# A change to a kernel

A Trainium2 kernel in Tile. Each change is traced through the code before it is run; then its result is given, and at the end why.

## The inputs

From the reference program:

~~~python
D_MODEL = 1024
BATCH = 1
SEQ = 256
DEPTH = 2
CHUNK = 64
Q_BLOCK = 128
HEAD_DIM = 64
H_SPARSE = 8
H_FOX = 8
H_IDX = 8
D_IDX = 64
TOPK_MAX = 256
ROPE_THETA = 500000.0
ROT_DIM = HEAD_DIM // 4
ROT_DIM_IDX = D_IDX // 4
D_FF = 2816
CONV_W = 3
N_BRANCH = 2
EPS = 1e-6
NEG_INF = -1e30
W_SPARSE = H_SPARSE * HEAD_DIM
W_FOX = H_FOX * HEAD_DIM
IN_SPLITS = (W_SPARSE, HEAD_DIM, HEAD_DIM, H_IDX * D_IDX, D_IDX, H_IDX,
             W_FOX, W_FOX, W_FOX, H_FOX, N_BRANCH * D_MODEL)
N_IN = W_SPARSE + 2 * HEAD_DIM + H_IDX * D_IDX + D_IDX + H_IDX + 3 * W_FOX + H_FOX + N_BRANCH * D_MODEL
N_BRANCH_2 = 5
BRANCH_W = D_MODEL // 4
HG_HEADS = 4
HG_DK = BRANCH_W // HG_HEADS
HG_CHUNK = 64
CONF_K = 31
SC_K = 3
AT_HEADS = 4
AT_KV_HEADS = 2
AT_HD = BRANCH_W // AT_HEADS
AT_BLOCK = 128
AT_WINDOW = 128
REL_BUCKETS = 32
REL_MAX_DIST = 128
MEM_LEN = 256
MEM_HEADS = 4
MEM_HD = BRANCH_W // MEM_HEADS
IN_WIDTH = sum(IN_COLS)
F32 = jnp.float32
_drawn_inputs = setup_inputs
def setup_inputs(seed=0):
    out = dict(first_inputs(seed))
    for name, value in second_inputs(seed + 1).items():
        if name != "x":
            out[name + "_2"] = value
    return out
def setup_inputs(seed=0):
    import zlib
    import numpy as np
    out = dict(_drawn_inputs(seed))
    spreads = {}
    factors = {'conf_dw_b_2': 10.362,
     'conf_ln_b_2': 18.98,
     'attn_sink_2': 39.475,
     'mem_norm_2': 8.0,
     'hg_lb_logits_2': 7.636,
     'hg_onorm_2': 4.532,
     'conf_ln_g_2': 7.125,
     'rel_bias_2': 4.856}
    for name, (base, spread) in spreads.items():
        noise = np.random.default_rng([zlib.crc32(name.encode()), seed]).standard_normal(out[name].shape)
        drawn = base * np.exp(spread * noise) if base else spread * noise
        out[name] = jnp.asarray(drawn.astype(out[name].dtype))
    for name, factor in factors.items():
        out[name] = (out[name] * factor).astype(out[name].dtype)
    return out
~~~

## The kernel

This version passes the check below. Parts that the changes do not touch are left out, as marked.

~~~python
import math
from contextlib import ExitStack
import numpy as np
import concourse.bass as bass
import concourse.tile as tile
from concourse import mybir
F32 = mybir.dt.float32
F32R = mybir.dt.float32r
BF = mybir.dt.bfloat16
I32 = mybir.dt.int32
U8 = mybir.dt.uint8
AF = mybir.ActivationFunctionType
OP = mybir.AluOpType
AX = mybir.AxisListType
P = 128
T = 256
KD = 8
HP = 300
# ... lines 19 to 27 left out
PACE_D = 3
EPS = 1e-6
# ... lines 30 to 49 left out
    def add(self, name, a):
        a = np.asarray(a)
        self.off[name] = self.n
        self.parts.append(a)
        self.n += a.shape[1]
# ... lines 55 to 94 left out
def host_arrays(inp):
# ... lines 96 to 123 left out
    hp = np.concatenate([np.arange(h * 64, h * 64 + 64) for h in (0, 2, 1, 3)])
    w2 = []
# ... lines 126 to 136 left out
        w2.append(_both(np.concatenate([d[n] for n in W2_ORDER], axis=1), 1024))
# ... lines 138 to 195 left out
def _param_offsets():
    c = _param_cols({k: np.zeros(s, np.float32) for k, s in _Shape.SHAPES.items()})
    return c.off, c.n
class Stream:
    RAW = 3
    SLOTS = 3
    def __init__(self, nc, pool):
        self.nc, self.pool = nc, pool
        self.items = []
        self.raw = {}
        self.hl = {}
# ... lines 207 to 211 left out
        self.nw_done = 0
    def add(self, ap):
        self.items.append(("w", ap, None))
        return len(self.items) - 1
# ... lines 216 to 223 stand in the diff
        return len(self.items) - 1
    def _dma(self):
        while self.dma_i < len(self.items) and self.dma_i < self.piece[0] + self.ahead:
            kind, ap, what = self.items[self.dma_i]
            if kind == "n":
                r = self.pool2.tile([P, 2048], F32, name="plain", bufs=2)
            elif kind == "g" and what[1]:
                r = self.pool2.tile([P, 2048], F32, name=what[1], bufs=5)
            else:
                r = self.pool.tile([P, 2048], F32, name="raw", bufs=self.RAW)
# ... lines 234 to 236 left out
    def _emit(self):
        i, j = self.piece
        if i >= len(self.items):
            return False
# ... lines 241 to 246 stand in the diff
        if kind in "wm" and j == 0:
# ... lines 248 to 266 stand in the diff
        self._dma()
        return True
    def pace(self, n=2):
        for _ in range(n):
            if not self._emit():
                break
    def need(self, i):
        while self.piece[0] <= i:
            assert self._emit(), f"stream item {i} is needed too early"
    def get(self, i):
        self.need(i)
# ... lines 278 to 284 stand in the diff
    PO, npc = _param_offsets()
    DB = dbg if dbg is not None else {}
    cst = es.enter_context(tc.tile_pool(name="cst", bufs=1))
    wp = es.enter_context(tc.tile_pool(name="wp", bufs=1))
    xp = es.enter_context(tc.tile_pool(name="xp", bufs=1))
    sm = es.enter_context(tc.tile_pool(name="sm", bufs=2))
    pp = es.enter_context(tc.tile_pool(name="pp", bufs=8, space=bass.MemoryType.PSUM))
    act, dve, pe = nc.scalar, nc.vector, nc.tensor
    def bank(name="ps"):
        return pp.tile([P, 512], F32, name=name, tag="ps")
    def dump(name, ap):
        if name in DB:
            nc.gpsimd.dma_start(DB[name], ap)
# ... lines 298 to 300 left out
    gm = tc.tile_pool(name="gm", bufs=1)
    gmp = gm.__enter__()
# ... lines 303 to 317 left out
    def pc(name, j=0, n=1):
        return pcol[:, PO[name] + j:PO[name] + j + n]
    mhalf = cst.tile([P, 8], F32, name="mhalf")
# ... lines 321 to 331 left out
    ws = Stream(nc, wp)
# ... lines 333 to 335 left out
    def gemv(l, it, tag=None):
        def fn(r, j):
            col = modc[l][:, 2 * it + j:2 * it + j + 1]
            v = r[:, j * 1024:(j + 1) * 1024]
            dve.scalar_tensor_tensor(v, v, 1.0, cb_box[0], op0=OP.mult, op1=OP.mult, accum_out=col)
# ... lines 341 to 348 left out
    def small_tables():
# ... lines 350 to 374 left out
        dump("cs16", cs16)
        dump("sn16", sn16)
    small_tables()
    S = {}
# ... lines 379 to 382 left out
    def stream_block1(l):
        order = []
        for i in W1_ORDER:
            order.append((("w1", l, i), a["w1"][l, i]))
        for i in range(4):
# ... lines 388 to 398 stand in the diff
        assert not todo
        assert not todo
        order = [(("wup", l, 0), a["wup"][l, 0]), (("wup", l, 1), a["wup"][l, 1]),
                 (("wup", l, 2), a["wup"][l, 2])]
        for i in range(3, NPAIR):
            order.append((("wup", l, i), a["wup"][l, i]))
            if i % 2 == 1:
                order.append((("wdn", l, (i - 3) // 2), a["wdn"][l, (i - 3) // 2]))
        order.append((("wdn", l, 10), a["wdn"][l, 10]))
        assert len(order) == 33
        todo = list(gffn[l])
        for n, (key, ap) in enumerate(order):
            S[key] = ws.add(ap)
# ... lines 412 to 422 stand in the diff
        for n in BR_ORDER:
            for i in range(4):
                S["wgate", l, n, i] = ws.add(a["wgate"][l, n, i])
                if i == 0:
                    S["wbr", l, n] = ws.add(a["wbr"][l, n])
        for i in range(4):
            S["wo2", l, i] = ws.add(a["wo2"][l, i])
# ... lines 430 to 438 stand in the diff
        pe.matmul(o, al, bh, start=False, stop=stop, skip_group_check=True)
    def split(h, lo, src):
        act.activation(h, src, AF.Copy)
        dve.tensor_tensor(lo, src, h.bitcast(F32), op=OP.subtract)
    def rstd(ss, n, scale, name, add=None):
        v = sm.tile([P, n], F32, name=name + "v")
        y = sm.tile([P, n], F32, name=name + "y")
        if add is None:
            dve.tensor_scalar(v, ss, scale, EPS, op0=OP.mult, op1=OP.add)
        else:
            dve.scalar_tensor_tensor(v, ss, scale, add, op0=OP.mult, op1=OP.add)
        nc.gpsimd.tensor_tensor(y, v, mhalf[:, 0:n], op=OP.pow)
        return y
    def bcast_tok(dst, y, c0=0):
        for t in range(2):
            pe.matmul(dst[:, t * P:(t + 1) * P], y[:, c0 + t:c0 + t + 1].to_broadcast([P, P]),
                      ident, start=(t == 0), stop=(t == 1), skip_group_check=True)
    class Stats:
        def __init__(self):
            self.ps = None
            self.first = True
            self.acc = None
        def add(self, sq, stop, w=None):
            n = 1 if w is None else 2
            if self.ps is None:
                self.ps = bank("st")
            for t in range(2):
                pe.matmul(self.ps[:, n * t:n * t + n], sq[:, t * P:(t + 1) * P], ones[:, 0:1] if w is None else w,
                          start=self.first, stop=stop, skip_group_check=True)
                self.first = False
        def square(self, src, k, scale=None, w=None, gather=0):
            q = sm.tile([P, T], F32, name="sq", bufs=3)
            self.last = act.activation(q, src, AF.Square, **({} if scale is None else {"scale": scale}))
            if k < gather:
                if k == 0:
                    self.acc = sm.tile([P, T], F32, name="sqa", bufs=1)
                    self.head = q
                else:
                    dve.tensor_tensor(self.acc, self.head if k == 1 else self.acc, q, op=OP.add)
            else:
# ... lines 479 to 509 stand in the diff
        if form == "B":
            s = slice(i * P, (i + 1) * P)
            mm3(o, wh[:, k, s], wl[:, k, s], xh[:, k, :], xl[:, k, :], start, k == nk - 1)
        else:
            s = slice(i * P, (i + 1) * P)
            mm3(o, xh[:, k, s], xl[:, k, s], wh[:, k, :], wl[:, k, :], start, k == nk - 1)
    def views(key, nk=KD):
        wh, wl = ws.get(S[key])
        return (wh.rearrange("p (k c) -> p k c", k=nk), wl.rearrange("p (k c) -> p k c", k=nk))
    def half_steps(key, form, xs, evac):
        def half(i):
            def f():
                b = bank("mm")
                w = views(key)
                for k in range(KD):
                    grp_k(b[:, 0:T], form, w, xs, i, k, KD, k == 0)
                if i == 1:
                    ws.done(S[key])
# ... lines 528 to 531 left out
    def chunk_steps(key, form, xs, evac, pace=2):
        box = {}
        def half(i):
            def f():
                if i == 0:
                    box["ps"] = bank("mm").rearrange("p (i c) -> p i c", i=2)
                    box["w"] = views(key)
                for k in range(KD):
                    grp_k(box["ps"][:, i, :], form, box["w"], xs, i, k, KD, i == 0 and k == 0)
                if i == 1:
                    ws.done(S[key])
                    evac(box["ps"])
                ws.pace(pace)
            return f
        return [half(0), half(1)]
    late = []
    def chunk5(keys, xs, evac, t_first=False):
        box = {}
        def part(q, t):
            def f():
                if q == 0:
                    box[t] = bank("mm")
                wh, wl = views(keys[q], 4)
                ts = slice(t * P, (t + 1) * P)
                for k in range(4):
                    j = 4 * q + k
                    mm3(box[t], xs[0][:, j, ts], xs[1][:, j, ts], wh[:, k, :], wl[:, k, :], j == 0, j == 7)
                if t == 1:
                    ws.done(S[keys[q]])
                while late:
                    late.pop(0)()
                if q == 1:
                    evac(t, box[t])
                ws.pace()
            return f
        return [part(q, t) for t in range(2) for q in range(2)] if t_first else [
            part(q, t) for q in range(2) for t in range(2)]
    def kmajor5(keys, xs, evac):
        w = [views(k, 4) for k in keys]
        ps = [bank("mm") for _ in range(2)]
        for k in range(KD):
            for t in range(2):
                wh, wl = w[k // 4]
                ts = slice(t * P, (t + 1) * P)
                mm3(ps[t], xs[0][:, k, ts], xs[1][:, k, ts], wh[:, k % 4, :], wl[:, k % 4, :], k == 0, k == KD - 1)
        for t in range(2):
            ws.done(S[keys[t]])
            evac(t, ps[t])
            ws.pace()
    def kmajor(keys, forms, xs, evacs):
        w = [views(k) for k in keys]
        ps = [bank("mm").rearrange("p (i c) -> p i c", i=2) for _ in keys]
# ... lines 584 to 587 left out
        for n, key in enumerate(keys):
# ... lines 589 to 592 left out
    def run(steps, active, hps, per=1):
# ... lines 594 to 611 left out
    def softmax_T(pool, t, nk, logits, pT, sink=None, from_sbuf=False):
# ... lines 613 to 617 left out
        for j in range(2):
            b = bank("lg").rearrange("p (i c) -> p i c", i=2)
            bs.append(b)
            src = logits(j, b)
# ... lines 622 to 651 left out
        for kt in range(nk // P):
# ... lines 653 to 657 left out
            else:
                act.activation(pT[:, kt], b, AF.Copy)
        yield
    km = [cst.tile([P, 2, T], F32, name=f"km{l}") for l in range(2)]
    vm = [cst.tile([P, 2, T], F32, name=f"vm{l}") for l in range(2)]
    fg2 = cst.tile([P, KD, 2], F32, name="fg2")
    dve.memset(fg2[:, :, 0], 1.0)
    dve.tensor_tensor(fg2[:, :, 1], pc("fing", 0, 8), pc("fing", 0, 8), op=OP.mult)
    cb_box.append(cbp)
    hh = xp.tile([P, KD, T], F32R, name="hh")
    hl = xp.tile([P, KD, T], F32R, name="hl")
    H = (hh, hl)
    def norm_rs(st):
        y = rstd(st.ps[:, 0:2], 2, 1.0 / 1024, "rs")
# ... lines 672 to 686 stand in the diff
    ws.pace(1)
    nc.sync.dma_start(x, a["xt"])
    ws.ahead = 8
    ws.pace(3)
    xst = Stats()
    for k in range(KD):
        xst.square(x[:, k, :], k, gather=KD - 1)
    h0 = sp.tile([P, KD, T], F32, name="h0")
    rb0 = norm_rs(xst)
    for k in range(0, KD, 2):
        dve.tensor_tensor(h0[:, k:k + 2, :], x[:, k:k + 2, :], rb0[:, None, :].to_broadcast([P, 2, T]), op=OP.mult)
    A1 = sm.tile([P, KD], F32, name="A1")
    sh1 = sm.tile([P, KD], F32, name="msh")
    for k in range(0, KD, 2):
        ks = slice(k, k + 2)
        ws.need(g_items[0, k // 2])
        dve.tensor_tensor(A1[:, ks], modc[0][:, 8 + k:10 + k], pc("mod_b0", 8 + k, 2), op=OP.add)
        dve.scalar_tensor_tensor(A1[:, ks], A1[:, ks], 1.0, pc("n1g0", k, 2), op0=OP.add, op1=OP.mult)
        dve.tensor_tensor(sh1[:, ks], modc[0][:, ks], pc("mod_b0", k, 2), op=OP.add)
        for i in (k, k + 1):
            act.activation(h0[:, i, :], h0[:, i, :], AF.Identity, bias=sh1[:, i:i + 1], scale=A1[:, i:i + 1])
    for k in range(SPL):
        split(hh[:, k::SPL, :], hl[:, k::SPL, :], h0[:, k::SPL, :])
# ... lines 710 to 741 stand in the diff
        w = ws.get(S["w1", 0, k // 4])
        for t in range(2):
            pe.matmul(ps0[t], h0[:, k, t * P:(t + 1) * P], w[:, k % 4 * 512:(k % 4 + 1) * 512],
                      start=(k == 0), stop=(k == KD - 1), skip_group_check=True)
    for n in range(2):
        del ws.hl[S["w1", 0, n]]
    st_pool.__exit__(None, None, None)
    def lower_bounds():
        lbc = sm.tile([P, 8], F32, name="lbc")
        lmx = sm.tile([P, 4], F32, name="lmx")
        dve.tensor_tensor(lmx, pc("lb0", 0, 4), pc("lb1", 0, 4), op=OP.max)
        for l in range(2):
            dve.tensor_tensor(lbc[:, 4 * l:4 * l + 4], pc(f"lb{l}", 0, 4), lmx, op=OP.subtract)
# ... lines 755 to 796 left out
    def mixer(l):
        b1 = tc.tile_pool(name="b1", bufs=1)
        bp = b1.__enter__()
        at = tc.tile_pool(name="at", bufs=1)
# ... lines 801 to 845 left out
        def sparse():
# ... lines 847 to 850 left out
            for t in range(2):
# ... lines 852 to 874 left out
                for r in range(8):
                    src = sc if r == 0 else wk
# ... lines 877 to 956 left out
        def ev_to(dst, scale=1.0):
# ... lines 958 to 964 left out
        steps = []
# ... lines 966 to 997 left out
        def split_a():
# ... lines 999 to 1001 left out
            for q in "hl":
                t = ap_.tile([P, 2, 10, 64], F32R, name="oa" + q, tag="tk", bufs=2)
                oa.append(t.rearrange("p a b c -> p (a b c)")[:, 0:1024].rearrange("p (k t) -> p k t", k=4))
            for k in range(4):
                split(oa[0][:, k, :], oa[1][:, k, :], oab[0][:, k, :])
        steps.append(split_a)
        for q in range(2):
            for f in range(2):
                steps.append(branch(0, q, f, oa, lambda c: None))
        run(steps, active, HPS_M[l])
        for k in range(4):
            split(hh[:, k, :], hl[:, k, :], oab[1][:, k, :])
# ... lines 1014 to 1019 stand in the diff
        def merge(c):
            m = mg.tile([P, 2, T], F32, name="m", bufs=3)
            dve.tensor_tensor(m, gate[0][c], gate[1][c], op=OP.add)
            split(mh[:, 2 * c:2 * c + 2, :], ml[:, 2 * c:2 * c + 2, :], m)
# ... lines 1024 to 1026 left out
        dump(f"mh{l}", mh.bitcast(F32))
        g1 = mod_part(l, 2, "mg1")
        g1h = sm.tile([P, KD], F32, name="g1h")
        dve.tensor_scalar(g1h, g1, 0.5, None, op0=OP.mult)
        st = Stats()
        def ev_half(c):
            def f(i, ps):
                k = 2 * c + i
                with tc.high_priority(HP):
                    dve.scalar_tensor_tensor(x[:, k, :], ps, g1h[:, k:k + 1], x[:, k, :], op0=OP.mult, op1=OP.add)
                    st.square(x[:, k, :], k, gather=KD - 1)
            return f
        def ev_out(c):
            def f(ps):
                for i in range(2):
                    ev_half(c)(i, ps[:, i, :])
# ... lines 1043 to 1057 stand in the diff
            nc.scalar.dma_start(cb_box[0], row_bcast(a["c"], 1024))
        sc2 = mod_part(l, 4, "msc")
# ... lines 1060 to 1066 stand in the diff
                      skip_group_check=True)
        Z = {}
        def ev_up(j):
            def f(ps):
                o = fp.tile([P, 2, T], F32, name="cv", bufs=3)
                for i in range(2):
                    c = i * NPAIR + j
                    act.activation(o[:, i, :], ps[:, i, :], AF.Identity, bias=pc(f"cb{l}", c), scale=pc(f"cw{l}_2", c))
                for i in range(2):
                    c = i * NPAIR + j
                    dve.scalar_tensor_tensor(o[:, i, 1:T], ps[:, i, 0:T - 1], pc(f"cw{l}_1", c), o[:, i, 1:T],
                                             op0=OP.mult, op1=OP.add)
                    dve.scalar_tensor_tensor(o[:, i, 2:T], ps[:, i, 0:T - 2], pc(f"cw{l}_0", c), o[:, i, 2:T],
                                             op0=OP.mult, op1=OP.add)
                s = fp.tile([P, T], F32, name="si", bufs=3)
# ... lines 1082 to 1088 left out
        def down(i):
            def f():
                wh, wl = views(("wdn", l, i), 2)
                zh, zl = Z.pop(i)
                for n in range(KD):
                    for k in range(2):
                        mm3(acc[n // 2][:, n % 2, :], wh[:, k, n * P:(n + 1) * P], wl[:, k, n * P:(n + 1) * P],
                            zh[:, k, :], zl[:, k, :], False, i == 10 and k == 1)
                ws.done(S["wdn", l, i])
                if i < 10:
                    ws.pace(PACE_D)
            return f
        steps = []
        kmajor([("wup", l, 0), ("wup", l, 1)], "BB", H, [ev_up(0), ev_up(1)])
        active = []
        if l == 0:
            bb = tc.tile_pool(name="bb", bufs=1)
            pb = position_bias(bb.__enter__())
            next(pb)
        steps += chunk_steps(("wup", l, 2), "B", H, ev_up(2))
        for j in range(3, NPAIR):
            steps += chunk_steps(("wup", l, j), "B", H, ev_up(j))
            if j % 2 == 1:
# ... lines 1112 to 1140 stand in the diff
        if l == 1:
            gm.__exit__(None, None, None)
            b2c = tc.tile_pool(name="b2c", bufs=1)
            cp = b2c.__enter__()
            hgc = cp.tile([P, 2, 9, P], F32R, name="hgc")
            hgm = cp.tile([P, 7, P], U8, name="hgm")
            bias = [cp.tile([P, 4, T], F32, name=f"bias{t}") for t in range(2)]
            ld = tc.tile_pool(name="ld", bufs=1)
            lp = ld.__enter__()
            for t in range(2):
                nc.scalar.dma_start(bias[t], bass.AP(tensor=scr.tensor, offset=scr.offset + 255 - P * t,
                                                     ap=[[511, P], [P * 512, 4], [1, T]]))
            hgf = lp.tile([P, 2, 9, P], F32, name="hgf")
            nc.scalar.dma_start(hgf, a["hgc"])
            act.activation(hgc, hgf, AF.Copy)
            hgmf = lp.tile([P, 7, P], F32, name="hgmf")
# ... lines 1157 to 1165 stand in the diff
    dump("bias0", bias[0])
# ... lines 1167 to 1191 stand in the diff
        aq = bp.tile([P, 2, T], F32, name="aq")
        mq = bp.tile([P, 2, T], F32, name="mq")
        aktk = bp.tile([P, 2, P], F32, name="aktk")
        av = bp.tile([P, 2, P], F32, name="av")
# ... lines 1196 to 1199 left out
        hgp = tc.tile_pool(name="hg", bufs=1)
        hp = hgp.__enter__()
        fs = hp.tile([P, 2, 2, T], F32, name="fs", tag="hgA", bufs=3)
# ... lines 1203 to 1212 stand in the diff
                dve.scalar_tensor_tensor(sz[n], sz[n], 1.0, ps, op0=OP.add, op1=OP.mult)
                if n == "s":
                    dve.scalar_tensor_tensor(sz[n], sz[n], 0.5, sc, op0=OP.mult, op1=OP.mult)
# ... lines 1216 to 1224 stand in the diff
            dve.memset(u[:, :, 0:15], 0.0)
            dve.memset(u[:, :, T + 15:T + 30], 0.0)
            dve.scalar_tensor_tensor(u[:, :, 15:T + 15], t, 1.0, ca, op0=OP.add, op1=OP.mult)
            active.append(conv())
        def ev_sv(ps):
# ... lines 1230 to 1232 left out
            for ft in range(2):
                dve.tensor_scalar(sc[:, ft, :], cv[:, ft, 0:T], pc(f"scw{l}", ft), None, op0=OP.mult)
                for k in (1, 2):
                    dve.scalar_tensor_tensor(sc[:, ft, :], cv[:, ft, k:k + T], pc(f"scw{l}", 2 * k + ft),
# ... lines 1237 to 1239 left out
        def hgrn():
            lbo = sm.tile([P, 4], F32, name="lbo")
# ... lines 1242 to 1253 left out
            kk = hp.tile([P, 2, 2, T], F32, name="kk", tag="hgA", bufs=3)
            dve.tensor_scalar(kk, fs, -1.0, 1.0, op0=OP.mult, op1=OP.add)
            dve.tensor_scalar(fs, fs, 2.0 ** -63, None, op0=OP.max)
            act.activation(fs, fs, AF.Ln)
            gh = hp.tile([P, 2, 2, T], F32R, name="gh", tag="hgA", bufs=3)
            act.activation(gh, fs, AF.Copy)
            yield
            kT = [hp.tile([P, 2, T], F32, name=f"kT{d}") for d in range(2)]
            for d in range(2):
                b = bank("tr").rearrange("p (f c) -> p f c", f=2)
# ... lines 1264 to 1266 left out
                act.activation(kT[d], b, AF.Copy)
            gl_ = hp.tile([P, 2, 2, T], F32R, name="gl", tag="hgA", bufs=3)
            dve.tensor_tensor(gl_, fs, gh.bitcast(F32), op=OP.subtract)
            ks = hp.tile([P, 2, T], F32, name="ks", tag="QK", bufs=4)
# ... lines 1271 to 1277 stand in the diff
                    t = 1 - s if cross else s
                    for ft in range(2):
                        for par in range(2):
                            r = slice(64 * par, 64 * par + 64)
                            pe.matmul(b[par][:, 2 * s + ft, :], kt[r, ft, s * P:(s + 1) * P],
                                      qt[r, ft, t * P:(t + 1) * P], start=True, stop=True, skip_group_check=True)
                return b
            for par, b in enumerate(scores(ks, hq, False)):
# ... lines 1286 to 1292 stand in the diff
                        for t in range(2):
                            o = b[:, t * T:(t + 1) * T]
                            if grp < 3:
                                cols = [hgc[:, d, 2 * grp:2 * grp + 2, :]]
                            elif t == 0:
# ... lines 1298 to 1303 left out
                        act.activation(E[:, d, :, ft, :, :].rearrange("p l t c -> p t l c"),
                                       b.rearrange("p (t l c) -> p t l c", t=2, l=2), AF.Exp)
                yield
                for li in range(2):
                    lev = 2 * grp + li
                    h = HG_LEVELS[lev]
                    Q = hp.tile([P, 2, T], F32, name="Q", tag="QK", bufs=4)
# ... lines 1311 to 1315 left out
                    def ev(d):
                        return E[:, d, li].rearrange("p f t c -> p (f t c)")
# ... lines 1318 to 1348 left out
            rb = bank("rb").rearrange("p (f c) -> p f c", f=2)
# ... lines 1350 to 1362 left out
        H2 = (hh, hl)
# ... lines 1364 to 1425 left out
        def conformer(pool):
# ... lines 1427 to 1435 left out
            st = Stats()
            for ft in range(2):
                st.add(q[:, ft, :], ft == 1)
            y = rstd(st.ps[:, 0:2], 2, 1.0 / 256, "rs")
            yield
            rb = bank("rb")
            bcast_tok(rb[:, 0:T], y)
            for ft in range(2):
                dve.scalar_tensor_tensor(c[:, ft, :], c[:, ft, :], pc(f"lng{l}", ft), rb[:, 0:T], op0=OP.mult,
                                         op1=OP.mult)
                dve.tensor_scalar(c[:, ft, :], c[:, ft, :], pc(f"lnb{l}", ft), None, op0=OP.add)
            act.activation(q, c, AF.Tanh, scale=0.5)
# ... lines 1448 to 1450 left out
            dump(f"yc{l}", sz["c"])
            yield
        keys = {n: ("w2", l, i) for n, i in W2I.items()}
        evs = {"hq": ("B", ev_to(hq)), "aq": ("B", ev_to(aq, 0.125)), "mq": ("B", ev_to(mq, 0.125)),
# ... lines 1455 to 1463 stand in the diff
            steps += chunk_steps(keys[n], evs[n][0], H2, evs[n][1])
        run(steps, active, HPS_W[l], R_HG[l])
        dve.scalar_tensor_tensor(sz["h"], sz["h"], 0.5, hg_box[0], op0=OP.mult, op1=OP.mult)
        dump(f"yh{l}", sz["h"])
        hgp.__exit__(None, None, None)
        ap2 = tc.tile_pool(name="at2", bufs=1)
        ap_ = ap2.__enter__()
        m = ap_.tile([P, 2, 1024], F32, name="m")
        ap3 = tc.tile_pool(name="at3", bufs=1)
        ap3_ = ap3.__enter__()
# ... lines 1474 to 1482 left out
        def branch_steps(pos, n):
            box = {}
            def begin():
                if n in (3, 4):
# ... lines 1487 to 1492 stand in the diff
                    mp_ = mp.__enter__()
                    mm_box.extend([mp, mp_.tile([P, KD, T], F32R, name="mh"), mp_.tile([P, KD, T], F32R, name="ml")])
                    gb = mp_.tile([P, 1024], F32, name="gb")
                    nc.scalar.dma_start(gb, row_bcast(a["npost"][l:l + 1], 1024))
                    xt = x_tok
                    if l == 0:
                        xt = mp_.tile([P, 2, 1024], F32, name="xt")
                        for t in range(2):
                            for q in range(2):
                                b = bank("tr")
                                for j in range(4):
                                    pe.transpose(b[:, j * P:(j + 1) * P], x[:, 4 * q + j, t * P:(t + 1) * P], ident)
                                act.activation(xt[:, t, q * 512:(q + 1) * 512], b, AF.Copy)
# ... lines 1506 to 1510 left out
            def after(i):
                def f(t, ps):
# ... lines 1513 to 1520 left out
                    mm = m[:, t, s]
# ... lines 1522 to 1526 left out
                    if pos == 4:
                        def turn():
                            mh, ml = mm_box[1:3]
# ... lines 1530 to 1548 left out
        steps = []
        for pos, n in enumerate(BR_ORDER):
# ... lines 1551 to 1553 left out
        mp, mh, ml, xt, gb = mm_box
        rt = m
        ss = sm.tile([P, 2, 2], F32, name="sso", bufs=1)
# ... lines 1557 to 1559 left out
        def ev_t(c, t, ps):
# ... lines 1561 to 1566 left out
            with tc.high_priority(HP):
                dve.tensor_tensor(s2[:, 0, t:t + 1], ss[:, t, 0:1], ss[:, t, 1:2], op=OP.add)
                y = rstd(s2[:, 0, t:t + 1], 1, 1.0 / 1024, "ro")
                for h, hs in enumerate(halves):
                    o = rt if l == 1 else x_tok
                    dve.scalar_tensor_tensor(o[:, t, hs], rt[:, t, hs], y, xt[:, t, hs], op0=OP.mult, op1=OP.add)
                    if l == 1:
                        nc.sync.dma_start(out[t, :, hs], o[:, t, hs])
                    else:
                        act.activation(rt[:, t, hs], o[:, t, hs], AF.Square, accum_out=sx[:, t, h:h + 1])
                if l == 0:
                    dve.tensor_tensor(s2[:, 1, t:t + 1], sx[:, t, 0:1], sx[:, t, 1:2], op=OP.add)
                    y = rstd(s2[:, 1, t:t + 1], 1, 1.0 / 1024, "rp")
                    for hs in halves:
                        act.activation(rt[:, t, hs], x_tok[:, t, hs], AF.Copy, scale=y)
        for c in range(2):
            for s in chunk5([("wo2", l, 2 * c), ("wo2", l, 2 * c + 1)], (mh, ml), lambda t, ps, c=c: ev_t(c, t, ps),
# ... lines 1584 to 1590 stand in the diff
                    for k in range(KD):
                        pe.transpose(bs[k // 2][:, k % 2, t * P:(t + 1) * P], rt[:, t, k * P:(k + 1) * P], ident)
                for k in range(KD):
                    g, b = pc("npre1", k), bs[k // 2][:, k % 2, :]
                    act.activation(hh[:, k, :], b, AF.Copy, scale=g)
                    dve.scalar_tensor_tensor(hl[:, k, :], b, g, hh[:, k, :].bitcast(F32), op0=OP.mult, op1=OP.subtract)
        mp.__exit__(None, None, None)
        ap2.__exit__(None, None, None)
        lpool.__exit__(None, None, None)
    for l in range(2):
        layer2(l, st)
        if stop == f"b2{l}":
            break
    b2c.__exit__(None, None, None)
    es.close()
def _launch_args(nc, arrays):
    return {k: nc.dram_tensor("in_" + k, v.shape, mybir.dt.from_np(v.dtype), kind="ExternalInput").ap()
            for k, v in arrays.items()}
# ... lines 1609 to 1619 left out
~~~

## The check

Each version is built for the chip and then run in the instruction-level simulator with its race detector on. The run must end, and the outputs must be finite and agree with the reference within bounds. A version can fail by a data race, a semaphore race, a deadlock, NaN or inf, wrong values, a read of memory that it has not written, or a refusal by the build. The simulator fills memory that was never written with NaN and refuses most reads of bytes that still belong to an earlier tile. Tile gives a tile its slot at its first write; tiles of one tag take their slots in the order in which the code first writes them, while other ready work may be reordered; a deadlock over slots is found when the kernel is built.

## Change 1, to the kernel above

~~~diff
--- before.py
+++ after.py
@@ -216,8 +216,8 @@
     def add_n(self, ap):
         self.items.append(("n", ap, None))
         return len(self.items) - 1
-    def add_m(self, ap, fn):
-        self.items.append(("m", ap, fn))
+    def add_m(self, ap, fn, home=None):
+        self.items.append(("m" if home is None else "h", ap, (fn, home)))
         return len(self.items) - 1
     def add_g(self, ap, fn, tag=None):
         self.items.append(("g", ap, (fn, tag)))
@@ -241,6 +241,8 @@
         kind, _, fn = self.items[i]
         if kind in "wm" and j == 0 and self.nw_started - self.nw_done >= self.SLOTS:
             return False
+        if kind == "h" and not fn[1]:
+            return False
         self._dma()
         r = self.raw[i]
         nc = self.nc
@@ -248,19 +250,21 @@
             self.nw_started += 1
             self.hl[i] = (self.pool.tile([P, 2048], F32R, name="wh", bufs=self.SLOTS),
                           self.pool.tile([P, 2048], F32R, name="wl", bufs=self.SLOTS))
+        if kind == "h" and j == 0:
+            self.hl[i] = tuple(fn[1][0].tile([P, 2048], F32R, name="mem" + q) for q in "hl")
         if kind == "w":
             h, lo = self.hl[i]
             s = slice(j * 1024, (j + 1) * 1024)
             nc.scalar.activation(h[:, s], r[:, s], AF.Copy)
             nc.vector.tensor_tensor(lo[:, s], r[:, s], h[:, s].bitcast(F32), op=OP.subtract)
-        elif kind == "m":
-            fn(r, *self.hl[i], j)
+        elif kind in "mh":
+            fn[0](r, *self.hl[i], j)
         elif kind == "g":
             fn[0](r, j)
         else:
             self.hl[i] = r
         j += 1
-        if j == {"w": 2, "g": 2, "n": 1, "m": 4}[kind]:
+        if j == {"w": 2, "g": 2, "n": 1, "m": 4, "h": 4}[kind]:
             del self.raw[i]
             i, j = i + 1, 0
         self.piece = (i, j)
@@ -278,7 +282,7 @@
         return self.hl[i]
     def done(self, i):
         del self.hl[i]
-        self.nw_done += 1
+        self.nw_done += self.items[i][0] != "h"
 def build(tc, a, out, dbg=None, stop=None):
     nc = tc.nc
     es = ExitStack()
@@ -388,11 +392,16 @@
             order.append((("wab", l, i), a["wab"][l, i]))
         for i in range(4):
             order.append((("wo1", l, i), a["wo1"][l, i]))
+        if l == 0:
+            order += [(("mem", 0), None), (("wmem", 0), a["wmem"][0, 0])]
         todo = list(gl[l])
         for n, (key, ap) in enumerate(order):
             if l == 0 and n < 3:
                 for it in START_G[n]:
                     gemv(0, it, "gst")
+            if key[0] == "mem":
+                stream_mem(0)
+                continue
             S[key] = ws.add_n(ap) if l == 0 and n < 2 else ws.add(ap)
             if n >= G_FROM[l] and todo:
                 gemv(*todo.pop(0))
@@ -412,11 +421,10 @@
             if n >= GF_FROM[l] and n % 2 == 0 and todo:
                 gemv(*todo.pop(0))
         assert not todo
-    def stream_mem(l):
-        S["mem", l] = ws.add_m(a["memt"].rearrange("p k t -> p (k t)"),
-                               lambda r, h, lo, j: mem_split(l, r, h, lo, j))
-        for i in range(2):
-            S["wmem", l, i] = ws.add(a["wmem"][l, i])
+    homes = [[], []]
+    def stream_mem(n):
+        S["mem", n] = ws.add_m(a["memt"].rearrange("p k t -> p (k t)"),
+                               lambda r, h, lo, j: mem_split(n, r, h, lo, j), homes[n] if n < 2 else None)
     def stream_block2(l):
         for i in range(17):
             S["w2", l, i] = ws.add(a["w2"][l, i])
@@ -430,9 +438,14 @@
     BR_ORDER = (2, 0, 3, 4, 1)
     for l in range(2):
         stream_block1(l)
-    for l in range(2):
-        stream_mem(l)
-        stream_block2(l)
+        if l == 0:
+            stream_mem(1)
+            S["wmem", 1] = ws.add(a["wmem"][0, 1])
+    stream_block2(0)
+    stream_mem(2)
+    for n in (2, 3):
+        S["wmem", n] = ws.add(a["wmem"][1, n - 2])
+    stream_block2(1)
     def mm3(o, ah, al, bh, bl, start, stop):
         pe.matmul(o, ah, bh, start=start, stop=False, skip_group_check=True)
         pe.matmul(o, ah, bl, start=False, stop=False, skip_group_check=True)
@@ -479,31 +492,35 @@
                 if k == gather and gather:
                     self.add(self.acc, False)
                 self.add(q, k == KD - 1, w)
-    def norm_apply(hh, hl, src, A, B, rsb):
+    def norm_apply(hh, hl, src, A, B, rsb, room=None):
         tmp = {}
-        nf = tc.tile_pool(name="nf", bufs=1)
-        pool = nf.__enter__()
+        ends = [None, None]
+        if room is None:
+            nf = tc.tile_pool(name="nf", bufs=1)
+            pool = nf.__enter__()
         def first(k):
-            h = pool.tile([P, T], F32, name="hf", bufs=3)
+            h = pool.tile([P, T], F32, name="hf", bufs=3) if room is None else room()
             tmp[k] = h
             dve.scalar_tensor_tensor(h, src[:, k, :], A[:, k:k + 1], rsb, op0=OP.mult, op1=OP.mult)
             if B is None:
-                act.activation(hh[:, k, :], h, AF.Copy)
+                ends[0] = act.activation(hh[:, k, :], h, AF.Copy)
             else:
-                act.activation(hh[:, k, :], h, AF.Identity, bias=B[:, k:k + 1])
+                ends[0] = act.activation(hh[:, k, :], h, AF.Identity, bias=B[:, k:k + 1])
         def second(k):
             h = tmp.pop(k)
             if B is None:
-                dve.tensor_tensor(hl[:, k, :], h, hh[:, k, :].bitcast(F32), op=OP.subtract)
+                ends[1] = dve.tensor_tensor(hl[:, k, :], h, hh[:, k, :].bitcast(F32), op=OP.subtract)
             else:
-                dve.scalar_tensor_tensor(hl[:, k, :], h, B[:, k:k + 1], hh[:, k, :].bitcast(F32),
-                                         op0=OP.add, op1=OP.subtract)
+                ends[1] = dve.scalar_tensor_tensor(hl[:, k, :], h, B[:, k:k + 1], hh[:, k, :].bitcast(F32),
+                                                   op0=OP.add, op1=OP.subtract)
         for k in range(KD):
             first(k)
             if k:
                 second(k - 1)
         second(KD - 1)
-        nf.__exit__(None, None, None)
+        if room is None:
+            nf.__exit__(None, None, None)
+        return ends
     def grp_k(o, form, w, xs, i, k, nk, start):
         wh, wl = w
         xh, xl = xs
@@ -672,15 +689,18 @@
         rb = bank("rb")
         bcast_tok(rb[:, 0:T], y)
         return rb[:, 0:T]
-    def norm_from(st, A, B):
+    def norm_from(st, A, B, ev=None):
         with tc.high_priority(HP):
-            norm_apply(hh, hl, x, A, B, norm_rs(st))
-    def norm1(l, st):
+            ends = norm_apply(hh, hl, x, A, B, norm_rs(st))
+        if ev is not None:
+            with tc.issue_after(ends[0].ins), tc.issue_after(ends[1].ins):
+                ev()
+    def norm1(l, st, ev=None):
         sc1 = mod_part(l, 1, "msc")
         A1 = sm.tile([P, KD], F32, name="A1")
         dve.scalar_tensor_tensor(A1, sc1, 1.0, pc(f"n1g{l}", 0, 8), op0=OP.add, op1=OP.mult)
         sh1 = mod_part(l, 0, "msh")
-        norm_from(st, A1, sh1)
+        norm_from(st, A1, sh1, ev)
     st_pool = tc.tile_pool(name="start", bufs=1)
     sp = st_pool.__enter__()
     ws.pool2, ws.ahead = sp, 1
@@ -710,32 +730,39 @@
     ws.ahead = ws.RAW
     mrs = cst.tile([P, 2], F32, name="mrs")
     mem_st = Stats()
-    def mem_split(l, r, h, lo, j):
+    def mem_split(n, r, h, lo, j):
         for k in (2 * j, 2 * j + 1):
-            g = pc(f"memn{l}", k)
+            g = pc(f"memn{n // 2}", k)
             s = slice(k * T, (k + 1) * T)
             act.activation(h[:, s], r[:, s], AF.Copy, scale=g)
-            if l == 0:
+            if n == 0:
                 mem_st.square(r[:, s], k, gather=KD - 1)
             dve.scalar_tensor_tensor(lo[:, s], r[:, s], g, h[:, s].bitcast(F32), op0=OP.mult, op1=OP.subtract)
-        if l == 0 and j == 3:
+        if n == 0 and j == 3:
             dve.tensor_copy(mrs, rstd(mem_st.ps[:, 0:2], 2, 1.0 / 1024, "rs"))
-    def mem_kv(l, pace=2):
-        xs = views(("mem", l))
-        def ev_k(ps):
-            act.activation(km[l], ps, AF.Copy)
-            b = bank("rb")
-            bcast_tok(b[:, 0:T], mrs)
-            dve.tensor_tensor(km[l], km[l], b[:, None, 0:T].to_broadcast([P, 2, T]), op=OP.mult)
-        def ev_v(ps):
-            for t in range(2):
-                act.activation(vm[l][:, t, :], ps[:, t, :], AF.Copy, scale=mrs[:, t:t + 1])
-        for s in (chunk_steps(("wmem", l, 0), "B", xs, ev_k, pace)
-                  + chunk_steps(("wmem", l, 1), "A", xs, ev_v, pace)):
-            s()
-        ws.done(S["mem", l])
-        dump(f"km{l}", km[l])
-        dump(f"vm{l}", vm[l])
+    def mem_mm(n, item=None):
+        l = n // 2
+        xs = views(("mem", n if item is None else item))
+        w = views(("wmem", n))
+        ps = bank("mm").rearrange("p (i c) -> p i c", i=2)
+        for i in range(2):
+            for k in range(KD):
+                grp_k(ps[:, i, :], "BA"[n % 2], w, xs, i, k, KD, i == 0 and k == 0)
+        ws.done(S["wmem", n])
+        if n != 2:
+            ws.done(S["mem", n if item is None else item])
+        def ev():
+            if n % 2:
+                for t in range(2):
+                    act.activation(vm[l][:, t, :], ps[:, t, :], AF.Copy, scale=mrs[:, t:t + 1])
+                dump(f"vm{l}", vm[l])
+            else:
+                act.activation(km[l], ps, AF.Copy)
+                b = bank("rb")
+                bcast_tok(b[:, 0:T], mrs)
+                dve.tensor_tensor(km[l], km[l], b[:, None, 0:T].to_broadcast([P, 2, T]), op=OP.mult)
+                dump(f"km{l}", km[l])
+        return ev
     lbk = cst.tile([P, 2, 4], F32, name="lbk")
     ps0 = [bank("mm") for _ in range(2)]
     for k in range(KD):
@@ -1014,6 +1041,8 @@
         at.__exit__(None, None, None)
         mp = tc.tile_pool(name="mg", bufs=1)
         mg = mp.__enter__()
+        if l == 0:
+            homes[0].append(mg)
         mh = mg.tile([P, KD, T], F32R, name="mh")
         ml = mg.tile([P, KD, T], F32R, name="ml")
         ob = (hh, hl)
@@ -1043,15 +1072,20 @@
             return f
         kmajor([("wo1", l, 0), ("wo1", l, 1)], "BB", (mh, ml), [ev_out(0), ev_out(1)])
         for c in range(2, 4):
+            if l == 0 and c == 3:
+                ws.need(S["wmem", 0])
             for s in half_steps(("wo1", l, c), "B", (mh, ml), ev_half(c)):
                 s()
+        ev = mem_mm(0) if l == 0 else None
         dump(f"xm{l}", x)
         mp.__exit__(None, None, None)
         b1.__exit__(None, None, None)
-        return st
-    def ffn(l, st, last):
+        return st, ev
+    def ffn(l, st, ev):
         fpool = tc.tile_pool(name="ffn", bufs=1)
         fp = fpool.__enter__()
+        if l == 0:
+            homes[1].append(fp)
         if l == 1:
             lower_bounds()
             cb_box[0] = fp.tile([P, 1024], F32, name="cbp1")
@@ -1060,7 +1094,7 @@
         A2 = sm.tile([P, KD], F32, name="A1")
         dve.scalar_tensor_tensor(A2, sc2, 1.0, pc(f"n2g{l}", 0, 8), op0=OP.add, op1=OP.mult)
         sh2 = mod_part(l, 3, "msh")
-        norm_from(st, A2, sh2)
+        norm_from(st, A2, sh2, ev)
         acc = [bank("acc").rearrange("p (i c) -> p i c", i=2) for _ in range(4)]
         for b in acc:
             pe.matmul(b.rearrange("p i (a c) -> p (i a) c", c=P), zbf, zbf[:, None, :].to_broadcast([P, 4, P]), start=True, stop=False,
@@ -1112,29 +1146,31 @@
                 steps.append(down((j - 3) // 2))
             if l == 0 and j == 4:
                 steps.append(lambda: active.append(pb))
+        steps.append(lambda: ws.need(S["wmem", 1] if l == 0 else S["w2", 0, 1]))
         steps.append(down(10))
         run(steps, active, HPS_F[l])
         if l == 0:
             bb.__exit__(None, None, None)
-        else:
-            mem_kv(0, 0)
         g2 = mod_part(l, 5, "mg1")
+        def upd(k):
+            return dve.scalar_tensor_tensor(x[:, k, :], acc[k // 2][:, k % 2, :], g2[:, k:k + 1], x[:, k, :],
+                                            op0=OP.mult, op1=OP.add)
+        if l == 1:
+            fpool.__exit__(None, None, None)
+            return upd, None
         st = Stats()
         with tc.high_priority(HP):
             for k in range(KD):
-                upd = dve.scalar_tensor_tensor(x[:, k, :], acc[k // 2][:, k % 2, :], g2[:, k:k + 1], x[:, k, :],
-                                               op0=OP.mult, op1=OP.add)
-                if last:
-                    st.square(x[:, k, :], k, w=fg2[:, k, :])
-                else:
-                    st.square(x[:, k, :], k, gather=4)
-        with tc.issue_after(upd.ins), tc.issue_after(st.last.ins):
-            ws.pace(PACE_D)
+                u = upd(k)
+                st.square(x[:, k, :], k, gather=4)
+        with tc.issue_after(u.ins), tc.issue_after(st.last.ins):
+            ev = mem_mm(1)
+            ws.pace(4)
         dump(f"xf{l}", x)
         fpool.__exit__(None, None, None)
-        return st
+        return st, ev
     for l in range(2):
-        st = mixer(l)
+        st, ev = mixer(l)
         if stop == f"mix{l}":
             es.close()
             return
@@ -1157,9 +1193,9 @@
             nc.scalar.dma_start(hgmf, a["hgm"])
             dve.tensor_copy(hgm, hgmf)
             ld.__exit__(None, None, None)
-        st = ffn(l, st, l == 1)
+        st, ev = ffn(l, st, ev)
         if l == 0:
-            norm1(1, st)
+            norm1(1, st, ev)
         if stop == f"ffn{l}":
             es.close()
             return
@@ -1167,25 +1203,7 @@
     dump("bias1", bias[1])
     W2I = {n: i for i, n in enumerate(W2_ORDER)}
     x_tok = x.rearrange("p (t a) c -> p t (a c)", t=2)
-    def layer2(l, st):
-        if l == 0:
-            A = sm.tile([P, KD], F32, name="A1")
-            dve.tensor_tensor(A, pc("fing", 0, 8), pc("npre0", 0, 8), op=OP.mult)
-            with tc.high_priority(HP):
-                ss = sm.tile([P, 2, 2], F32, name="ss4")
-                dve.tensor_copy(ss, st.ps[:, 0:4].rearrange("p (t n) -> p n t", n=2))
-                v1 = sm.tile([P, 2], F32, name="v1")
-                dve.tensor_scalar(v1, ss[:, 0, :], EPS / 1024, EPS * EPS, op0=OP.mult, op1=OP.add)
-                y12 = rstd(ss[:, 1, :], 2, 1.0 / 1024, "rt", add=v1)
-                rb = bank("rb")
-                bcast_tok(rb[:, 0:T], y12)
-                y1 = rstd(ss[:, 0, :], 2, 1.0 / 1024, "rs")
-                rb1 = bank("rb")
-                bcast_tok(rb1[:, 0:T], y1)
-                norm_apply(hh, hl, x, A, None, rb[:, 0:T])
-            for k in range(KD):
-                dve.scalar_tensor_tensor(x[:, k, :], x[:, k, :], pc("fing", k), rb1[:, 0:T], op0=OP.mult,
-                                         op1=OP.mult)
+    def layer2(l, upd):
         lpool = tc.tile_pool(name="b2", bufs=1)
         bp = lpool.__enter__()
         sz = {n: bp.tile([P, 2, T], F32, name="sz" + n) for n in ("h", "c", "s", "a", "m")}
@@ -1203,10 +1221,46 @@
         hv = hp.tile([P, 2, T], F32, name="hv")
         hq = hp.tile([P, 2, T], F32, name="hq")
         active = []
+        HU, rsc = H, [{}, {}]
+        if l == 0:
+            A = sm.tile([P, KD], F32, name="A1")
+            dve.tensor_tensor(A, pc("fing", 0, 8), pc("npre0", 0, 8), op=OP.mult)
+            HU = tuple(hp.tile([P, KD, T], F32R, name="hu" + q, tag=g) for q, g in (("h", "E"), ("l", "ST")))
+            st = Stats()
+            with tc.high_priority(HP):
+                for k in range(KD):
+                    upd(k)
+                    if k % 2 == 0:
+                        q = hp.tile([P, 2, T], F32, name="qx", tag="QK", bufs=4)
+                    act.activation(HU[0][:, k, :], x[:, k, :], AF.Copy, scale=A[:, k:k + 1])
+                    act.activation(q[:, k % 2, :], x[:, k, :], AF.Square)
+                    dve.scalar_tensor_tensor(HU[1][:, k, :], x[:, k, :], A[:, k:k + 1], HU[0][:, k, :].bitcast(F32),
+                                             op0=OP.mult, op1=OP.subtract)
+                    st.add(q[:, k % 2, :], k == KD - 1, fg2[:, k, :])
+                dump("xf1", x)
+                ss = sm.tile([P, 2, 2], F32, name="ss4")
+                dve.tensor_copy(ss, st.ps[:, 0:4].rearrange("p (t n) -> p n t", n=2))
+                v1 = sm.tile([P, 2], F32, name="v1")
+                dve.tensor_scalar(v1, ss[:, 0, :], EPS / 1024, EPS * EPS, op0=OP.mult, op1=OP.add)
+                y12 = rstd(ss[:, 1, :], 2, 1.0 / 1024, "rt", add=v1)
+                y1 = sm.tile([P, 2], F32, name="y1", bufs=1)
+                dve.tensor_scalar(v1, ss[:, 0, :], 1.0 / 1024, EPS, op0=OP.mult, op1=OP.add)
+                nc.gpsimd.tensor_tensor(y1, v1, mhalf[:, 0:2], op=OP.pow)
+            rsc = [{"scale": y12[:, t:t + 1]} for t in range(2)]
+        def norm_b2():
+            rb = bank("rb")
+            bcast_tok(rb[:, 0:T], y12)
+            norm_apply(hh, hl, x, A, None, rb[:, 0:T],
+                       lambda: hp.tile([P, 2, T], F32, name="hf2", tag="QK", bufs=4)[:, 0, :])
+        def norm_x():
+            rb = bank("rb")
+            bcast_tok(rb[:, 0:T], y1)
+            for k in range(KD):
+                dve.scalar_tensor_tensor(x[:, k, :], x[:, k, :], pc("fing", k), rb[:, 0:T], op0=OP.mult, op1=OP.mult)
         def ev_to(dst, scale=1.0):
             return lambda ps: act.activation(dst, ps, AF.Copy, scale=scale)
         def ev_f(t, ps):
-            act.activation(fs[:, :, t, :], ps.rearrange("p (d c) -> p d c", d=2), AF.Sigmoid)
+            act.activation(fs[:, :, t, :], ps.rearrange("p (d c) -> p d c", d=2), AF.Sigmoid, **rsc[t])
         def ev_z(n):
             def f(ps):
                 act.activation(sz[n], ps, AF.Tanh, scale=0.5)
@@ -1216,9 +1270,9 @@
                     dump(f"ys{l}", sz[n])
             return f
         def ev_hi(t, ps):
-            act.activation(hv[:, t, :], ps[:, 0:T], AF.Copy)
-            act.activation(aktk[:, t, :], ps[:, T:T + P], AF.Copy)
-            act.activation(av[:, t, :], ps[:, T + P:2 * T], AF.Copy)
+            act.activation(hv[:, t, :], ps[:, 0:T], AF.Copy, **rsc[t])
+            act.activation(aktk[:, t, :], ps[:, T:T + P], AF.Copy, **rsc[t])
+            act.activation(av[:, t, :], ps[:, T + P:2 * T], AF.Copy, **rsc[t])
         def ev_cb(ps):
             t = bp.tile([P, 2, T], F32, name="tt", tag="tt")
             act.activation(t, ps, AF.Tanh, scale=0.5)
@@ -1271,7 +1325,8 @@
             dve.tensor_tensor(ks, kT[0], kT[1], op=OP.add)
             yield
             yield
-            ST = [hp.tile([P, 2, 4, P], F32, name=f"ST{x_}") for x_ in range(2)]
+            ST = hp.tile([P, 2, 2, 4, P], F32, name="STs", tag="ST")
+            ST = [ST[:, 0], ST[:, 1]]
             def scores(kt, qt, cross):
                 b = [bank("S").rearrange("p (h c) -> p h c", h=4) for _ in range(2)]
                 for s in range(2):
@@ -1286,7 +1341,7 @@
                 act.activation(ST[0][:, par], b, AF.Copy)
             yield
             for grp in range(4):
-                E = hp.tile([P, 2, 2, 2, 2, P], F32, name="E", bufs=1)
+                E = hp.tile([P, 2, 2, 2, 2, P], F32, name="E", tag="E")
                 for d in range(2):
                     for ft in range(2):
                         b = bank("ex")
@@ -1455,9 +1510,11 @@
                "ca": ("B", ev_to(ca, 0.5)), "cb": ("B", ev_cb), "sc": ("B", ev_to(sc)), "sv": ("B", ev_sv),
                "sb": ("B", ev_sb), "sz": ("B", ev_z("s")), "az": ("B", ev_z("a")), "mz": ("B", ev_z("m")),
                "cz": ("B", ev_z("c")), "hz": ("B", ev_z("h"))}
-        kmajor5([keys["hf_f"], keys["hf_b"]], H2, ev_f)
+        kmajor5([keys["hf_f"], keys["hf_b"]], HU, ev_f)
+        if l == 0:
+            norm_b2()
         steps = []
-        steps += chunk5([keys["hi"], keys["akv"]], H2, ev_hi)
+        steps += chunk5([keys["hi"], keys["akv"]], HU, ev_hi)
         steps += chunk_steps(keys["hq"], "B", H2, evs["hq"][1])
         steps.append(lambda: active.append(hgrn()))
         for n in W2_ORDER[5:]:
@@ -1487,6 +1544,8 @@
                     finish(gens["at"])
                 if n == 1:
                     finish(gens["cf"])
+                if pos == 1 and l == 0:
+                    norm_x()
                 if pos == 4:
                     ap3.__exit__(None, None, None)
                     mp = tc.tile_pool(name="mh2", bufs=1)
@@ -1584,7 +1643,11 @@
                             t_first=(c == 0)):
                 s()
         if l == 0:
-            mem_kv(1)
+            for n in (2, 3):
+                ev = mem_mm(n, 2)
+                ws.pace()
+                ev()
+                ws.pace()
             with tc.high_priority(HP):
                 bs = [bank("tr").rearrange("p (i c) -> p i c", i=2) for _ in range(4)]
                 for t in range(2):
~~~

### Trace

1. The diff, in order.
   - `add_m` gains `home`. Kind "h" puts its `memh`/`meml` pair (8 KiB each per partition) in a borrowed pool, takes no `wh`/`wl` slot and is not counted in `nw_done`.
   - Stream order: `mem 0` and `wmem 0` follow `wo1 0..3` of layer 0. `mem 1` and `wmem 1` follow block1(0). `mem 2` and `wmem 2,3` come after block2(0).
   - `norm_apply` gains `room` and returns `ends`. `norm_from` and `norm1` gain `ev`.
   - `mem_kv` becomes `mem_mm(n)` with a delayed evacuation.
   - mixer: `homes[0].append(mg)`, and `ws.need(S["wmem", 0])` before the last `wo1` chunk.
   - ffn: `homes[1].append(fp)`, a `need` before `down(10)`. For l=1 it returns `upd`.
   - layer2: `HU` takes tags "E" and "ST", `qx`/`hf2` take "QK", `y12` is applied as a scale, and `norm_x` is delayed.

2. Stream bookkeeping. Is an "h" item counted on one side only? `if kind in "wm" and j == 0` starts the count, and "h" is not in "wm". `done` adds `self.items[i][0] != "h"`, which is 0 for it. The two sides agree. The "m" item (`mem 2`, home None) passes `(None-home)` through the tuple `(fn, home)`, and `fn[0]` is called for "mh". Consistent.

3. Can a `need` meet an empty home? `mem 0` sits after `wo1 3`, and every need up to `wo1 3` stops before it. `homes[0]` is filled before the merge. `mem 1` is forced by the step before `down(10)`, where `homes[1]` is already filled. At that point `wdn 10` holds one weight slot and `wmem 1` another, within the 3. The assert holds for these.

4. HU tags. `HU[0]` is [P,8,256] F32R, 8192 bytes; `E` is 2·2·2·2·128·4 = 8192 bytes. `HU[1]` and `STs` (2·2·4·128·4 = 8192) match as well. HU is last read by `chunk5([hi, akv], HU)`, while hgrn is made active only after the `hq` chunk. No cycle there. "QK": four `qx` tiles, each freed by its stats matmuls, then eight `hf2` tiles, at most two live. Fine.

5. Scale by `y12`. `hf`, `hb`, `hi` and `akv` have tokens on output partitions, so `scale=y12[:, t:t + 1]` is per token. HU omits exactly that factor. For l=1 `rsc` is two empty dicts and HU is H. ScalarE accepts a [P,1] scale, and `x` is read by `norm_b2` before `norm_x` overwrites it. The values agree.

6. `upd` after `fpool.__exit__`: it reads `acc` (pool `pp`), `g2` (pool `sm`) and `x`, none of them in fp. The four acc banks plus `st` leave three for `mm`. Closes.

7. `mem_split(0)` in its new place. It calls `mem_st.square(r[:, s], k, gather=KD - 1)`, which uses `sm.tile([P, T], F32, name="sq", bufs=3)` and, at k=0, `self.acc = sm.tile([P, T], F32, name="sqa", bufs=1)`. Who else holds "sqa" then? The mixer's own `st = Stats()` runs `st.square(x[:, k, :], k, gather=KD - 1)` in `ev_half`, over the `wo1` chunks: k=0..3 in `kmajor`, k=4,5 for c=2, and k=6,7 for c=3. Its acc is first written at k=1 and last read at k=7, by `self.add(self.acc, False)`.

8. When do the four pieces of `mem 0` get traced?
   - Upper end: `if l == 0 and c == 3: ws.need(S["wmem", 0])` finishes them all before the half steps of c=3, so before st's k=6 and k=7.
   - Lower end: the stream is sequential and `mem 0` is behind `wo1 3`. With `wo1 0`, `wo1 1` and `wo1 2` started, `nw_started - nw_done` is 3, so `wo1 3` cannot start until `wo1 0` is done. That happens in `kmajor`, whose closing lines 589 to 592 are left out.
   - From there `wo1 3` takes two pieces and `mem 0` four. A default `pace` gives two pieces, so the four mem pieces would hardly precede `evacs[0]`, which traces st's k=0 and k=1. They fall, wholly or partly, between st's k=1 and k=7.

9. Slots by hand, for mem traced after st's k=5.
   - "sqa", one slot: st.acc holds it and frees it only after the k=7 matmul.
   - mem k=0: q0 is written to "sq" and kept as `head`. mem k=1: q1 is written, and the DVE add `acc = head + q1` is mem_st.acc's first write, which needs the "sqa" slot. It waits for st's k=7.
   - q0 and q1 are read only by that add. q2 is written, and its add waits on acc. All three "sq" slots are now held.
   - mem q3..q7, and then st's q6 and q7, come later in the same tag. st's q6 is first written after mem's q3, which never gets a slot. st's k=7 therefore never runs and st.acc is never freed.
   
   The cycle is: st.acc release → st k=6 square → "sq" slot → mem adds → "sqa" slot → st.acc release.

10. Does a partial overlap escape? Suppose mem's j=0 is traced ahead of st's k=1. Then mem_st.acc owns "sqa", and its release needs mem k=7. st's k=0 head, k=1 and k=2 squares hold the "sq" slots while st.acc waits, and mem's later squares stand behind them. The same cycle arises the other way round. `tc.high_priority(HP)` changes priority but not the order in which tiles of a tag are first written. Only all four mem pieces before st's k=1 would avoid it, and step 8 speaks against that.

11. Was this overlap there before? Formerly `mem 0` followed both block1 streams, was drained during `ffn(1)`, and `mem_kv(0, 0)` finished before that function's `st` was created. The two accumulations were apart in time.

12. Remaining: the 16 KiB added to mg and to fp. The totals cannot be formed, since the pools' other tiles are in lines left out. `mem 1` does no squares, because `if n == 0` guards them.

13. Weighing: the layer2 rework and the stream counts close. The two Stats sharing one "sqa" slot and three "sq" slots form a wait cycle whenever mem_split(0) lies inside the mixer's accumulation, and the `need` before c=3 pushes it there. The expected result is a slot deadlock found at the build. The doubts are the hidden lines of `kmajor` and the space totals.

Verdict before the run: it deadlocks (chance of passing: 8 in 100).

### Result

The version deadlocked.

~~~text
DeadlockException: Deadlock detected!
Tile sq_2205 (needed by I-2206, InstActivation from kernel.py::484) is waiting for a slot of tag 'sq' (without tag= or offset=, a tile's tag is its name) of pool 'sm' (bufs=3); all of that tag's slots are held by sq_2190, sq_2195, sq_2200.
Tile sqa_2192 (needed by I-2197, InstTensorTensor from kernel.py::490) is waiting for a slot of tag 'sqa' (without tag= or offset=, a tile's tag is its name) of pool 'sm' (bufs=1); all of that tag's slots are held by sqa_2166.
Tile wh_2335 (needed by I-2337, InstActivation from kernel.py::258) is waiting for a slot of tag 'wh' (without tag= or offset=, a tile's tag is its name) of pool 'wp' (bufs=3); all of that tag's slots are held by wh_2053, wh_2171, wh_2298.
Tile raw_2304 (needed by I-2305, InstDMACopy from kernel.py::234) is waiting for a slot of tag 'raw' (without tag= or offset=, a tile's tag is its name) of pool 'wp' (bufs=3); all of that tag's slots are held by raw_1991, raw_2177, raw_2267.
If the tiles on a line above must be live at the same time, raise bufs= for their tag or give some of them another tag.
  line 1679, in kernel: with tile.TileContext(nc) as tc:
~~~

## Trying a fix

Step 9 found this cycle: `sqa_2166` is the mixer's sum, `sqa_2192` (for I-2197) the memory's, and `sq_2190`, `sq_2195`, `sq_2200` its first squares, blocking `sq_2205`. The `wh` and `raw` waits likely follow. The memory sum must leave "sqa".

~~~diff
--- before.py
+++ after.py
@@ -737,5 +737,5 @@
             act.activation(h[:, s], r[:, s], AF.Copy, scale=g)
             if n == 0:
-                mem_st.square(r[:, s], k, gather=KD - 1)
+                mem_st.square(r[:, s], k)
             dve.scalar_tensor_tensor(lo[:, s], r[:, s], g, h[:, s].bitcast(F32), op0=OP.mult, op1=OP.subtract)
         if n == 0 and j == 3:
~~~

With `gather` 0, each memory square goes straight to two matmuls that free its "sq" slot, so only the mixer's head and sum stay held. No SBUF is added. One PSUM bank lives through the four memory pieces, beside two `mm` banks or so of eight. The sum's rounding order changes slightly. The 16 KiB pairs in `mg` and `fp`, and any wait that the first cycle hid, remain the doubts. Chance of passing: 75 in 100.

The patched version passed the check.

The run confirms that the memory sum can do without "sqa", and that the 16 KiB pairs in `mg` and `fp` fit. It was not made on a chip. The patch cures the fault and keeps the whole change. It gives up the gathered sum: 16 small matmuls replace four, and six VectorE adds go. "must leave" is too strong: a second "sqa" slot would break this cycle too. The `wh` and `raw` waits had no cycle of their own, since the patch leaves those tags alone and passes. The try is wrong that the mixer's head stays held: its last reader is the k=1 add, which was traced before the memory squares, so only the sum stays held.

## Why change 1 failed

The rule, from the code's tags and the message: a tag's slots go in first-write order, and a slot is freed only after its tile's last access. Two accumulations open together therefore cannot share a one-slot sum when the later one fills the input ring before the earlier one has written its last input. In the earlier kernel `mem 0` came behind both `stream_block1` streams, so outside the mixers' accumulations, and `mem_kv(0, 0)` finished before `st = Stats()` in `ffn(1)`.

On a chip. The build stops while the instructions are being ordered, so no program exists and nothing reaches a chip.

The trace in hindsight. The forecast was right, and step 9 decided it.

Its placement was a guess: "for mem traced after st's k=5" is false. Only 23 ids lie between `sqa_2166` and `sq_2190`, while the half before k=4 alone takes 8 × 3 = 24 matmuls. Only 14 more lie between `sq_2190` and `sq_2205`. The memory squares k=0 to k=3 therefore come before st's k=4, and at least k=4 to k=7 queue behind them, not only "st's q6 and q7". The cycle is unchanged. For the same reason step 13 is wrong that the `need` before c=3 "pushes it there": the squares k=0 to k=3 that close the cycle were traced before the c=2 half steps, so that call did not place them.

Step 8 rested partly on `kmajor`'s left-out closing lines. Step 10's reverse case did not occur. Its "Only all four mem pieces before st's k=1 would avoid it" is false: with mem's j=0 first and its other pieces traced before st's k=2, st's two squares leave one "sq" slot through which the memory squares pass, and the memory sum is freed. Step 12's doubt about space in `mg` and `fp` is settled by the patched version, which keeps those tiles there and passes.

To carry over. When a change moves an accumulating helper to another point of a stream, list every tag it shares with an accumulation open at that point, and walk the first writes: an accumulator with one slot plus a short ring of inputs can close a cycle.
